# A change to a kernel

A Trainium2 kernel in Tile for eight cores. Each change is traced through the code before it is run; then its result is given, and at the end why.

## The inputs

From the reference program:

~~~python
D_MODEL = 1024
BATCH = 1
SEQ = 512
DEPTH = 2
SSD_HEADS = 16
SSD_HEAD_DIM = 64
SSD_INNER = SSD_HEADS * SSD_HEAD_DIM
SSD_GROUPS = 2
SSD_STATE = 128
SSD_CONV = 4
SSD_CHUNK = 128
SSD_CONV_CH = SSD_INNER + 2 * SSD_GROUPS * SSD_STATE
SB_HEADS = 16
SB_HEAD_DIM = 64
SB_INNER = SB_HEADS * SB_HEAD_DIM
SB_BLOCK = 128
HY_SPLITS = [SSD_INNER, SSD_INNER + SSD_CONV_CH, SSD_INNER + SSD_CONV_CH + SSD_HEADS,
             SSD_INNER + SSD_CONV_CH + SSD_HEADS + SB_INNER,
             SSD_INNER + SSD_CONV_CH + SSD_HEADS + 2 * SB_INNER]
HY_IN_COLS = SSD_INNER + SSD_CONV_CH + SSD_HEADS + 3 * SB_INNER
HY_MIX = SSD_INNER + SB_INNER
ML_HEADS = 8
ML_QK_DIM = 64
ML_V_DIM = 128
ML_QK = ML_HEADS * ML_QK_DIM
ML_V = ML_HEADS * ML_V_DIM
ML_CHUNK = 128
ML_GATE_CAP = 15.0
ML_SPLITS = [ML_QK, 2 * ML_QK, 2 * ML_QK + ML_V, 2 * ML_QK + 2 * ML_V,
             2 * ML_QK + 2 * ML_V + ML_HEADS]
ML_IN_COLS = 2 * ML_QK + 2 * ML_V + 2 * ML_HEADS
D_FF = 2816
~~~

The reference program's inputs, by name, type and shape, before any split over the cores:

~~~text
x: bfloat16 [1, 512, 1024]
norm_w: bfloat16 [2, 2, 1024]
hy_in_w: bfloat16 [1, 1024, 5648]
ssd_conv_w: bfloat16 [1, 4, 1536]
ssd_conv_b: bfloat16 [1, 1536]
ssd_dt_bias: bfloat16 [1, 16]
ssd_a_log: bfloat16 [1, 16]
ssd_d: bfloat16 [1, 16]
ssd_norm_w: bfloat16 [1, 1024]
sb_q_norm_w: bfloat16 [1, 64]
sb_k_norm_w: bfloat16 [1, 64]
hy_out_w: bfloat16 [1, 2048, 1024]
ml_in_w: bfloat16 [1, 1024, 3088]
ml_i_b: bfloat16 [1, 8]
ml_f_b: bfloat16 [1, 8]
ml_norm_w: bfloat16 [1, 1024]
ml_out_w: bfloat16 [1, 1024, 1024]
ffn_up_w: bfloat16 [2, 1024, 5632]
ffn_conv_w: bfloat16 [2, 3, 5632]
ffn_conv_b: bfloat16 [2, 5632]
ffn_down_w: bfloat16 [2, 2816, 1024]
~~~

## The kernel

This version passes the check below. Parts that the changes do not touch are left out, as marked.

~~~python
from concourse import mybir
import concourse.bass as bass
A = mybir.ActivationFunctionType
O = mybir.AluOpType
BF = mybir.dt.bfloat16
F32 = mybir.dt.float32
S8 = ("core_a", "core_b", "hbm")
NEG = -1e30
G8 = [list(range(8))]
UNITS = [[[(0, 0, 0, 256), (1, 256, 128, 128)]],
         [[(2, 0, 256, 256), (3, 256, 384, 128)], [(0, 0, 256, 256), (1, 256, 256, 256)]]]
AG = "R p f -> S p R f"
# ... lines 13 to 25 left out
def kernel(tc, ins, outs):
    nc = tc.nc
    V, P, T, SP, G = nc.vector, nc.scalar, nc.tensor, nc.sync, nc.gpsimd
    out = outs[0]
    x = ins["x"][0]
    def after(later, earlier, cls=mybir.DependencyClass.NoSync):
        tc.add_manual_dep(later.ins, earlier.ins.name, mybir.DependencyInfo(cls, mybir.DependencyReason.DATA), reason="order")
    with tc.sbuf_pool(name="cst", bufs=1) as cst, tc.sbuf_pool(name="wts", bufs=1) as wts, \
# ... lines 34 to 39 left out
        def wb():
            return wbp.tile([128, 512], BF, name="wb", tag="wb")
        P.preload_act_table_set("natural_log_exp_and_others")
        eG = [[big.tile([128, 8, 256], BF, name=f"eG{j}{H}") for H in range(2)] for j in range(3)]
        xt = [eG[2][H][:].rearrange("p r f -> p (r f)").rearrange("p (t c) -> p t c", t=2) for H in range(2)]
        for H in range(2):
# ... lines 46 to 48 left out
        pr3 = cst.tile([6, 128], BF, name="pr3")
        prc = cst.tile([4, 3, 128], BF, name="prc")
        prb = cst.tile([1, 3, 128], BF, name="prb")
        prf = cst.tile([8, 2, 352], BF, name="prf")
# ... lines 53 to 76 left out
        wB = hload(2, (pid // 4) * 128 + 2048)
        wC = hload(3, (pid // 4) * 128 + 2304)
        wxs = hload(4, pid * 128 + 1024)
        wz = hload(5, pid * 128)
        fcw, fcb = ins["ffn_conv_w"], ins["ffn_conv_b"]
        for l in range(2):
            SP.dma_start(out=prf[0:6, l, :], in_=fcw[l].rearrange("t (g c) -> (t g) c", g=2)[:, bass.ds(pid * 352, 352)])
            SP.dma_start(out=prf[6:8, l, :], in_=fcb[l].rearrange("(g c) -> g c", g=2)[:, bass.ds(pid * 352, 352)])
        SP.dma_start(out=pr3[0:1, :], in_=ins["ssd_norm_w"][:, :])
        SP.dma_start(out=pr3[1:2, :], in_=ins["ml_norm_w"][:, :])
        SP.dma_start(out=pr3[2:6, :], in_=nw[:, bass.ds(pid * 128, 128)])
# ... lines 88 to 93 left out
        def load_ffn(l):
            if l == 0:
                u = wts.tile([128, 8, 2, 352], BF, name=f"wup{l}")
            else:
                u = hyt[:].rearrange("p i f -> p (i f)")[:, 0:5632].rearrange("p (k g c) -> p k g c", k=8, g=2)
            src = ins["ffn_up_w"][l].rearrange("(k p) c -> p k c", p=128)
            r = []
            for gv in range(2):
                r.append(SP.dma_start(out=u[:, :, gv, :], in_=src[:, :, bass.ds(pid * 352 + 2816 * gv, 352)]))
            d = wts.tile([128, 8, 3, 128], BF, name=f"wdn{l}")
            ds_ = ins["ffn_down_w"][l].rearrange("(r q) c -> q r c", q=352)
            for j in range(3):
                n = 128 if j < 2 else 96
                r.append(SP.dma_start(out=d[0:n, :, j, :], in_=ds_[j * 128:j * 128 + n, :, :]))
            return u, d, r
        def load_ml():
            mlw = ins["ml_in_w"][0].rearrange("(k p) c -> p k c", p=128)
            r = []
            wvg = wts.tile([128, 8, 130], BF, name="wvg")
            r.append(wload("", pid * 128 + 1024, 128, mlw, dst=wvg[:, :, 0:128])[1])
            r.append(wload("", pid + 3072, 1, mlw, dst=wvg[:, :, 128:129])[1])
            r.append(wload("", pid + 3080, 1, mlw, dst=wvg[:, :, 129:130])[1])
            wqk = wts.tile([128, 8, 128], BF, name="wqk")
            r.append(wload("", pid * 64, 64, mlw, dst=wqk[:, :, 0:64])[1])
            r.append(wload("", pid * 64 + 512, 64, mlw, dst=wqk[:, :, 64:128])[1])
            wo, d = wload("wo", pid * 128 + 2048, 128, mlw)
            r.append(d)
            wml = wts.tile([128, 8, 128], BF, name="wml")
            r.append(SP.dma_start(out=wml[:], in_=ins["ml_out_w"][0].rearrange("(k p) c -> p k c", p=128)))
            return wvg, wqk, wo, wml, r
        def const(name, fill, dt, sel=None):
            c = cst.tile([128, 128], dt, name=name)
            G.memset(c[:], fill)
            if sel:
                pat, cm, op, f = sel
                G.affine_select(out=c[:], in_=c[:], pattern=[[pat, 128]], compare_op=op, fill=f, base=0, channel_multiplier=cm)
# ... lines 130 to 133 left out
        G.memset(blk[:], 0.0)
        G.memset(blk[0:64, 0:64], 1.0)
        G.memset(blk[64:128, 64:128], 1.0)
        eps = cst.tile([128, 1], F32, name="eps")
        G.memset(eps[:], 1e-6)
        halfr = cst.tile([1, 256], BF, name="halfr")
        G.memset(halfr[:], 0.5)
        mhalf = cst.tile([128, 2], F32, name="mhalf")
        G.memset(mhalf[:], -0.5)
        for i, nm in ((0, "sb_q_norm_w"), (1, "sb_k_norm_w")):
            G.dma_start(out=pr1[i:i + 1, :].rearrange("o (h c) -> o h c", h=2), in_=ins[nm][0:1, :].unsqueeze(1).to_broadcast([1, 2, 64]))
        for i, nm in ((0, "ssd_dt_bias"), (2, "ssd_a_log"), (4, "ssd_d"), (6, "ml_i_b"), (7, "ml_f_b")):
            G.dma_start(out=hrow[:, i:i + (2 if i < 6 else 1)], in_=ins[nm][0:1, :])
# ... lines 147 to 153 left out
        def params(rows, n, nm, w=128, behind=None):
            p = ps(BF, (128, 64))
            i = T.transpose(p[0:w, 0:n], rows, ident[0:n, 0:n])
            if behind is not None:
                after(i, behind)
            r = cst.tile([128, n], F32, name=nm)
            V.tensor_copy(r[0:w, :], p[0:w, 0:n])
            return r
        prm0 = params(pr0[:], 8, "prm0")
# ... lines 163 to 169 left out
        eSt = [big.tile([8, 4, 256], BF, name=f"eSt{H}") for H in range(2)]
        eY = eSB
        shared = [*eSB, *eSSD, *eHa, *eHb, *eSt] + [eG[j][H] for j in range(3) for H in range(2)]
        for H in range(2):
            ss = wk.tile([128, 2], F32, name="ss")
            P.activation(eG[0][H][:].rearrange("p r f -> p (r f)")[:, 0:1024], xt[H][:, 0, :], A.Square, accum_out=ss[:, 0:1])
            V.scalar_tensor_tensor(out=eG[1][H][:].rearrange("p r f -> p (r f)")[:, 0:1024], in0=xt[H][:, 1, :], scalar=1.0, in1=xt[H][:, 1, :], op0=O.mult, op1=O.mult, accum_out=ss[:, 1:2])
            l1 = wk.tile([128, 2], F32, name="l1")
            P.activation(l1[:], ss[:], A.Ln, scale=1.0 / 1024, bias=eps[:])
            rs = wk.tile([128, 2], F32, name="rs1")
            P.activation(rs[:], l1[:], A.Exp, scale=-0.5)
            for tt in range(2):
                t = 2 * H + tt
                xn = eHa[H][:].rearrange("p r f -> p (r f)")[:, tt * 1024:(tt + 1) * 1024]
                V.tensor_scalar(out=xn, in0=xt[H][:, tt, :], scalar1=rs[:, tt:tt + 1], scalar2=None, op0=O.mult)
# ... lines 185 to 188 left out
                                in1=prm0[:, 0:5].unsqueeze(2).to_broadcast([128, 5, 128]), op=O.mult)
                for k in range(5, 8):
                    P.activation(xnT[:, k, t * 128:(t + 1) * 128], p[:, k, :], A.Copy, scale=prm0[:, k:k + 1])
        with tc.manual_schedule(engines={mybir.EngineType.PE, mybir.EngineType.Activation, mybir.EngineType.DVE, mybir.EngineType.Pool}), \
                tc.collective(replica_groups=G8, shared_outs=[e[:] for e in shared], sems=36) as cc:
            sems = list(cc.sems)
            def bcast(dst, src, pat=AG):
                s = sems.pop(0)
                cc.remote_dma_broadcast_einops(dst, src, remote_sem=s, repeat=pat)
                cc.wait_inc(s, 16, acquire=[dst])
            def stats_sq(src):
                sq = wb()
                P.activation(sq[:, 0:256], src, A.Square)
                return sq
            def stats(H, slot, src):
                stats_row(H, slot, stats_sq(src))
            def stats_row(H, slot, sq):
                p = ps()
                T.matmul(p[0:1, 0:256], ones[:, 0:1], sq[:, 0:256], start=True, stop=True)
# ... lines 208 to 213 stand in the diff
                    T.matmul(p[:, tt:tt + 1], eSt[H][:, slot, tt * 128:(tt + 1) * 128], ones[0:8, 0:1], start=True, stop=True)
                ms = wk.tile([128, 2], F32, name="ms", bufs=4)
                V.tensor_scalar(out=ms[:], in0=p[:, 0:2], scalar1=1.0 / 1024, scalar2=1e-6, op0=O.mult, op1=O.add)
                rc = wk.tile([128, 2], F32, name="rc", bufs=4)
                G.tensor_tensor(out=rc[:], in0=ms[:], in1=mhalf[:], op=O.pow)
                return rc
            def rstd_p2(rc):
                d = wk.tile([128, 2, 128], BF, name="rsd")
                for tt in range(2):
                    V.tensor_scalar(out=d[:, tt, :], in0=ident[:], scalar1=rc[:, tt:tt + 1], scalar2=None, op0=O.mult)
                return d
            def rstd_p3(d):
# ... lines 226 to 232 stand in the diff
                P.activation(ln[:], ap, A.Ln, scale=scale, bias=eps[:])
                rs = wf() if dt == F32 else wb()
                i = P.activation(rs[:], ln[:], A.Exp, scale=-0.5)
                return rs, i
            prm = params(pr1[:], 2, "prm")
            pconv = [params(prc[:, n, :], 4, f"pconv{n}") for n in range(3)]
            qws = cst.tile([128, 1], F32, name="qws")
            V.tensor_scalar(out=qws[:], in0=prm[:, 0:1], scalar1=0.125, scalar2=None, op0=O.mult)
            diags = big.tile([128, 12, 128], BF, name="diags")
            for i in (4, 5, 6, 7, 8, 9, 10, 11, 0, 1, 2, 3):
                V.tensor_scalar(out=diags[:, i, :], in0=ident[:], scalar1=pconv[i // 4][:, i % 4:i % 4 + 1], scalar2=0.5, op0=O.mult, op1=O.mult)
            last_proj = [None]
            def projT(w, parts=1):
                p = ps()
                for H in range(parts):
                    cs = slice(512 // parts * H, 512 // parts * (H + 1))
                    for k in range(8):
                        last_proj[0] = T.matmul(p[:, cs], w[:, k, :], xnT[:, k, cs], start=(k == 0), stop=(k == 7))
                return p
            hbf = cst.tile([128, 8], F32, name="hbf")
            aneg = cst.tile([128, 2], F32, name="aneg")
# ... lines 254 to 266 stand in the diff
                return o, i
            def v_half(hf):
                p = ps(F32, (128, 2, 256))
                for tt in range(2):
                    t = hf * 2 + tt
                    for k in range(8):
                        T.matmul(p[:, tt, 0:130], xnT[:, k, t * 128:(t + 1) * 128], wvd[:, k, :], start=(k == 0), stop=(k == 7))
                V.tensor_copy(v[:, 2 * hf:2 * hf + 2, :], p[:, :, 0:128])
# ... lines 275 to 284 stand in the diff
            for h in range(2):
# ... lines 286 to 294 stand in the diff
                V.memset(u[:, 0:3], 0.0)
            def projH(w, H):
                p = ps()
                for k in range(8):
                    T.matmul(p[:, 0:256], w[:, k, :], xnT[:, k, 256 * H:256 * H + 256], start=(k == 0), stop=(k == 7))
                return p
            def u_in(i, H, p):
                V.tensor_copy(us[i][:, 3 + 256 * H:259 + 256 * H], p[:, 0:256])
            def conv_mm(i, H):
                p2 = ps()
                for tap in range(4):
                    T.matmul(p2[:, 0:256], diags[:, 4 * i + tap, :], us[i][:, 256 * H + tap:256 * H + tap + 256], start=(tap == 0), stop=False)
                T.matmul(p2[:, 0:256], prb[:, i, :], halfr[:], start=False, stop=True)
                return p2
            def conv_silu(i, H, p2):
                t = wf()
                P.activation(t[:, 0:256], p2[:, 0:256], A.Tanh)
                V.scalar_tensor_tensor(out=[xsT, BT, CT][i][:, 256 * H:256 * H + 256], in0=t[:, 0:256], scalar=1.0, in1=p2[:, 0:256], op0=O.add, op1=O.mult)
            def z_silu(H, p):
# ... lines 314 to 337 stand in the diff
            da = wk.tile([128, 4, 2], F32, name="da")
            V.tensor_tensor(out=da[:], in0=dt_[:], in1=aneg[:].unsqueeze(1).to_broadcast([128, 4, 2]), op=O.mult)
            pre = wk.tile([128, 4, 2], F32, name="pre")
            V.memset(pre[:, 0, :], 0.0)
            for t in range(1, 4):
                V.tensor_tensor(out=pre[:, t, :], in0=pre[:, t - 1, :], in1=da[:, t - 1, :], op=O.add)
            def cum(zp, unit, sps, fresh):
                first = fresh
                for i, off, t0, n in unit:
                    T.matmul(zp[:, off:off + n], Lneg[:], sps[i][0], start=first, stop=False, skip_group_check=True)
                    first = False
                    for j in range(i + 1, 4):
                        if j in sps:
                            ap, tj, nj = sps[j]
                            T.matmul(zp[:, off + tj - t0:off + tj - t0 + nj], negones[:], ap, start=False, stop=True, skip_group_check=True)
            def sb_logits(H, h):
                hs = slice(64 * h, 64 * h + 64)
                res, sps = [], {}
                for unit in UNITS[H]:
                    zp = ps()
                    N = sum(u[3] for u in unit)
                    for idx, (i, off, t0, n) in enumerate(unit):
                        T.matmul(zp[:, off:off + n], kT[hs, i * 128:(i + 1) * 128], qT[hs, t0:t0 + n], start=(idx == 0), stop=False, skip_group_check=True)
                    for i, off, t0, n in unit:
                        if t0 == i * 128:
                            T.matmul(zp[:, off:off + 128], ident[:], negmask[:], start=False, stop=True, skip_group_check=True)
                    spf = wf()
                    ip = P.activation(spf[:, 0:N], zp[:, 0:N], A.Softplus)
                    after(ip, last_nle)
                    sp_ins.append(ip)
                    sp = wb()
# ... lines 369 to 379 stand in the diff
                    if zp is None:
                        zp = ps()
                        cum(zp, unit, sps, True)
                        V.tensor_tensor(out=d[:, 0:N], in0=zp[:, 0:N], in1=d[:, 0:N], op=O.add)
                    else:
                        cum(zp, unit, sps, False)
                        V.tensor_tensor(out=d[:, 0:N], in0=zp[:, 0:N], in1=d[:, 0:N], op=O.subtract)
            def sb_exp(H, h, order):
                ws = []
                for unit, N, zp, d in lg[H, h][0]:
                    w = wb()
                    i = P.activation(w[:, 0:N], d[:, 0:N], A.Exp)
                    for o in order:
                        after(i, o)
                    ws.append((unit, w))
                return ws, i
            def sb_mm(H, h, ysb, ws):
                hs = slice(64 * h, 64 * h + 64)
                first = True
                for unit, w in ws:
                    for i, off, t0, n in reversed(unit):
# ... lines 401 to 415 left out
            def dec_diag(H):
                d = wf()[:].rearrange("p (h t n) -> p h t n", h=2, t=2)
                G.tensor_tensor(out=d[:], in0=identf[:].unsqueeze(1).unsqueeze(1).to_broadcast([128, 2, 2, 128]),
# ... lines 419 to 427 left out
            def dec_exp(H, ui, row, rm):
                pair = []
                for h in range(2):
                    dc = wf()
                    for i, off, t0, n in UNITS[H][ui]:
                        c0 = h * 256 + t0 - 256 * H
                        o = off
                        if t0 == i * 128:
                            P.activation(dc[:, off:off + 128], rm[:, c0:c0 + 128], A.Exp, bias=nA[:, h, i:i + 1])
                            c0, o, n = c0 + 128, off + 128, n - 128
                        if n > 0:
                            P.activation(dc[:, o:o + n], row[:, c0:c0 + n], A.Exp, bias=nA[:, h, i:i + 1])
                    pair.append(dc)
                return pair
            def ssd_cb(H, ui):
                p = ps()
                for i, off, t0, n in UNITS[H][ui]:
                    T.matmul(p[:, off:off + n], BT[:, i * 128:(i + 1) * 128], CT[:, t0:t0 + n], start=True, stop=True)
                return p
            def ssd_m(H, ui, p, dec):
                N = sum(u[3] for u in UNITS[H][ui])
                ms = []
                for h in range(2):
                    m = wb()
                    V.tensor_tensor(out=m[:, 0:N], in0=p[:, 0:N], in1=dec[ui][h][:, 0:N], op=O.mult)
                    ms.append(m)
                return ms
            def ssd_mm(H, ui, yss, ms):
                for h in range(2):
                    hs = slice(64 * h, 64 * h + 64)
                    for idx, (i, off, t0, n) in enumerate(UNITS[H][ui]):
                        c0 = t0 - 256 * H
                        T.matmul(yss[hs, c0:c0 + n], xdt[:, i, hs], ms[h][:, off:off + n], start=(ui == 0 and idx == 0), stop=True, skip_group_check=True)
            def ssd_send(H, yss):
                cs = slice(256 * H, 256 * H + 256)
                yv = wf()
                V.scalar_tensor_tensor(out=yv[:, 0:256], in0=xsT[:, cs], scalar=dcol[:], in1=yss[:, 0:256], op0=O.mult, op1=O.add)
                V.scalar_tensor_tensor(out=yv[:, 0:256], in0=yv[:, 0:256], scalar=0.5, in1=zs[:, cs], op0=O.mult, op1=O.mult)
                yb = big.tile([128, 256], BF, name=f"yssb{H}")
                V.tensor_scalar(out=yb[:], in0=yv[:, 0:256], scalar1=pc(0), scalar2=None, op0=O.mult)
# ... lines 468 to 474 stand in the diff
                V.tensor_scalar(out=hb_[:, 0:256], in0=h[:], scalar1=pc(ncol), scalar2=None, op0=O.mult)
                bcast(eH[idx][H][:], hb_[:, 0:256])
                return stats_sq(h[:])
            def send_h(H, idx, slot, h, ncol):
                stats_row(H, slot, send_h1(H, idx, h, ncol))
            def out0_B(H):
                pB = ps()
                for tt in range(2):
                    T.matmul(pB[:, tt * 128:(tt + 1) * 128], xown[:, 2 * H + tt, :], ident[:], start=(tt == 0), stop=False, skip_group_check=True)
                for r in range(8):
                    T.matmul(pB[:, 0:256], why[:, 8 + r, :], eSB[H][:, r, :], start=False, stop=(r == 7), skip_group_check=True)
                return pB
            def out0_A(H):
                pA = ps()
                for r in range(8):
                    T.matmul(pA[:, 0:256], why[:, r, :], eSSD[H][:, r, :], start=(r == 0), stop=(r == 7))
                return pA
            def out0_add(H, pA, pB, rs):
                h0[H] = h = big.tile([128, 256], F32, name=f"hres{H}")
                tmp = wf()
                V.tensor_tensor(out=tmp[:, 0:256], in0=pA[:, 0:256], in1=rs, op=O.mult)
                V.tensor_tensor(out=h[:], in0=pB[:, 0:256], in1=tmp[:, 0:256], op=O.add)
                return send_h1(H, 0, h, 3)
            class Ffn:
# ... lines 499 to 501 left out
                def r1(s):
                    s.rcol = rstd_p1(s.H, s.slot)
                def r2(s):
                    s.d = rstd_p2(s.rcol)
                def r3(s):
                    s.rs = rstd_p3(s.d)
# ... lines 508 to 516 left out
                def ev(s, j):
                    H, u, p = s.H, uf[j], s.p[j]
                    n = 128 if j < 2 else 96
                    V.tensor_tensor(out=u[0:n, :, 2 + 256 * H:258 + 256 * H], in0=p[0:n], in1=s.rs[0:n, :].unsqueeze(1).to_broadcast([n, 2, 256]), op=O.mult)
                def vv(s, j):
# ... lines 522 to 525 left out
                    P.activation(vv, u[0:n, 1, 256 * H:256 * H + 256], A.Identity, scale=pv[0:n, 1:2], bias=pv[0:n, 7:8])
# ... lines 527 to 534 left out
                def gb(s, j):
                    H, l = s.H, s.l
                    n = 128 if j < 2 else 96
                    c, vv, pm = s.c[j], s.v[j], prmf[l][j]
                    sg = wf()[0:n, 0:256]
                    gb = wb()
                    P.activation(sg, c[0:n, 0:256], A.Tanh, scale=0.5, bias=prmh[l][j][0:n, 6:7])
# ... lines 542 to 550 left out
            def add_res(H, p, old, nm, dt=F32):
                h = big.tile([128, 256], dt, name=f"{nm}{H}")
# ... lines 553 to 555 left out
            G.memset(vx[:, :, 128:129], 1.0)
            zeros = cst.tile([128, 256], F32, name="zeros")
            G.memset(zeros[:], 0.0)
# ... lines 559 to 561 left out
            mact = P.activation
            class Ml:
# ... lines 564 to 566 left out
                def rstd(s):
                    s.rc = rstd_p1(s.H, s.slot)
                def r2(s):
                    s.d = rstd_p2(s.rc)
                def r3(s):
                    s.rs = rstd_p3(s.d)
                def proj(s):
                    H, e, rc = s.H, s.e, s.rc
                    s.pv = p = ps(F32, (128, 2, 256))
                    for tt in range(2):
                        for k in range(8):
                            T.matmul(p[:, tt, 0:130], e[:, k, tt * 128:(tt + 1) * 128], wvg[:, k, :], start=(k == 0), stop=(k == 7))
                def vx(s):
                    for tt in range(2):
                        P.activation(vx[:, 2 * s.H + tt, 0:128], s.pv[:, tt, 0:128], A.Copy, scale=s.rc[:, tt:tt + 1])
                def g1(s):
# ... lines 583 to 586 left out
                    if s.H == 0:
                        mact(gt[:], gt[:], A.Tanh, scale=1.0 / 15.0)
                        return
                    V.tensor_scalar(out=gt[:], in0=gt[:], scalar1=500.0, scalar2=None, op0=O.min)
                    mact(gt[:], gt[:], A.Exp, scale=2.0 / 15.0)
                def g2(s):
# ... lines 593 to 601 left out
                    mact(lf[:], cap[:, :, 1], A.Exp, scale=-1.0)
                def g3(s):
                    mact(s.lf[:], s.lf[:], A.Ln, bias=1.0)
                def qk(s):
                    H, e = s.H, s.e
                    s.pqk = p = ps()
                    for k in range(8):
                        T.matmul(p[:, 0:256], wqk[:, k, :], e[:, k, :], start=(k == 0), stop=(k == 7))
                def mqk(s, i):
                    if i == 0:
                        s.mq = mq = wk.tile([64, 256], BF, name="mq")
                        V.scalar_tensor_tensor(out=mq[:], in0=s.pqk[0:64, 0:256], scalar=0.125, in1=s.rs[0:64, :], op0=O.mult, op1=O.mult)
                    else:
                        V.tensor_tensor(out=mk[:, 256 * s.H:256 * s.H + 256], in0=s.pqk[64:128, 0:256], in1=s.rs[64:128, :], op=O.mult)
                def ol(s):
                    H, e = s.H, s.e
                    s.po = po = ps()
                    for k in range(8):
                        T.matmul(po[:, 0:256], wo[:, k, :], e[:, k, :], start=(k == 0), stop=(k == 7))
                def oev(s):
                    s.og = big.tile([128, 256], F32, name=f"og{s.H}")
# ... lines 623 to 629 stand in the diff
                    if s.H == 0:
                        V.tensor_scalar(out=s.og[:], in0=s.og[:], scalar1=1e18, scalar2=None, op0=O.min)
                    else:
                        V.tensor_scalar(out=s.og[:], in0=s.og[:], scalar1=1.0, scalar2=0.5, op0=O.add, op1=O.mult)
                def ogate3(s):
                    mact(s.og[:], s.og[:], A.Ln, bias=1.0)
                    mact(s.og[:], s.og[:], A.Exp, scale=-1.0)
                def c1(s):
                    H, lf, ts = s.H, s.lf, s.ts
                    pre = wk.tile([128, 3], F32, name="prel")
                    if H == 0:
                        V.memset(pre[:, 0:1], 0.0)
                    else:
                        V.tensor_copy(pre[:, 0:1], carry["sum"])
                    for tt in range(2):
                        V.tensor_tensor(out=pre[:, tt + 1:tt + 2], in0=pre[:, tt:tt + 1], in1=lf[:, tt:tt + 1], op=O.add)
                    carry["sum"] = pre[:, 2:3]
                    pb = ps()
                    T.matmul(pb[:, 0:2], U[:], lf[:], start=True, stop=False)
# ... lines 649 to 660 left out
                def c2(s):
# ... lines 662 to 666 left out
                    V.tensor_tensor(out=md, in0=Mrow[:].rearrange("p (t n) -> p t n", t=2),
                                    in1=maskA[:].unsqueeze(1).to_broadcast([128, 2, 128]), op=O.subtract)
# ... lines 669 to 672 left out
                    V.tensor_tensor(out=emt[:], in0=s.nB[:], in1=pm[:, 0:2], op=O.subtract)
                    s.md = md
                def c2b(s):
                    for ui in range(len(UNITS[s.H])):
                        s.dec(ui)
                    mact(s.emt[:], s.emt[:], A.Exp)
                def dec(s, ui):
# ... lines 680 to 682 left out
                    for unit in UNITS[H][ui:ui + 1]:
                        dc = wf()
                        for i, off, t0, n in unit:
                            c0 = t0 - 256 * H
                            o = off
                            if t0 == i * 128:
                                mact(dc[:, off:off + 128], md[:, c0 // 128, :], A.Exp, scale=-1.0, bias=ucol[:, i:i + 1])
                                c0, o, n = c0 + 128, off + 128, n - 128
                            if n > 0:
                                mact(dc[:, o:o + n], Mrow[:, c0:c0 + n], A.Exp, scale=-1.0, bias=ucol[:, i:i + 1])
                        s.decs.append(dc)
                def sc(s):
                    H = s.H
                    s.psc = []
                    for ui, unit in enumerate(UNITS[H]):
                        p = ps()
                        s.psc.append(p)
                        for i, off, t0, n in unit:
                            c0 = t0 - 256 * H
                            T.matmul(p[:, off:off + n], mk[:, i * 128:(i + 1) * 128], s.mq[:, c0:c0 + n], start=True, stop=True)
                def scx(s):
                    s.sws = {}
                    for ui, unit in enumerate(UNITS[s.H]):
                        p = s.psc[ui]
                        N = sum(u[3] for u in unit)
                        m = wb()
                        V.tensor_tensor(out=m[:, 0:N], in0=p[:, 0:N], in1=s.decs[ui][:, 0:N], op=O.mult)
                        for i, off, t0, n in unit:
                            s.sws[i] = (m, off, t0)
                def nm(s):
# ... lines 713 to 721 left out
                def nm2(s):
# ... lines 723 to 725 left out
                    mact(den[:], num[:, :, 128], A.Abs)
                    for tt in range(2):
                        jk = wk.tile([128, 128], BF, name="jk")
                        mact(jk[:], num[:, tt, 0:128], A.Square, accum_out=ssn[:, tt:tt + 1])
# ... lines 730 to 734 left out
                    if H == 0:
                        mact(r2[:], r2[:], A.Ln, scale=1.0 / 128, bias=eps[:])
                        mact(r2[:], r2[:], A.Exp, scale=-0.5)
                    else:
                        V.tensor_scalar(out=r2[:], in0=r2[:], scalar1=1.0 / 128, scalar2=1e-6, op0=O.mult, op1=O.add)
                        G.tensor_tensor(out=r2[:], in0=r2[:], in1=mhalf[:], op=O.pow)
# ... lines 741 to 746 left out
                def tr(s):
# ... lines 748 to 751 left out
                    V.scalar_tensor_tensor(out=ym[:], in0=p[:], scalar=pc(1), in1=s.og[:, 0:256], op0=O.mult, op1=O.mult)
                    bcast(eY[s.H][:], ym[:])
            def out1(H):
                p = ps()
                for r in range(8):
                    T.matmul(p[:, 0:256], wml[:, r, :], eY[H][:, r, :], start=(r == 0), stop=(r == 7))
# ... lines 758 to 767 left out
            def fin1(H, p):
                h3 = add_res(H, p, h2[H], "h3", BF)
                p = ps(BF, (128, 256))
                for tt in range(2):
                    T.transpose(p[:, tt * 128:(tt + 1) * 128], h3[:, tt * 128:(tt + 1) * 128], ident[:])
                ob = big.tile([128, 2, 128], BF, name=f"ob{H}")
                V.tensor_copy(ob[:].rearrange("p t c -> p (t c)"), p[:])
                dst = eO[H][:].rearrange("p r f -> p (r f)").rearrange("p (t r c) -> p t r c", t=2, r=8)
                bcast(dst, ob[:], "R p t c -> S p t R c")
                for tt in range(2):
                    (SP if tt == 0 or H == 0 else P).dma_start(out=o4[:, 2 * H + tt, :], in_=dst[:, tt, :, :].rearrange("p r c -> p (r c)"))
            def pc(i):
                return prm3[:, i:i + 1]
            xdt = big.tile([128, 4, 128], BF, name="xdt")
            def xd(H):
                xp = ps(BF, (128, 2, 128))
                for tt in range(2):
                    T.transpose(xp[:, tt, :], xsT[:, (2 * H + tt) * 128:(2 * H + tt + 1) * 128], ident[:])
                return xp
            def xd2(H, xp):
                V.tensor_tensor(out=xdt[:, 2 * H:2 * H + 2, :].rearrange("p t (h d) -> p t h d", h=2), in0=xp[:].rearrange("p t (h d) -> p t h d", h=2),
                                in1=dt_[:, 2 * H:2 * H + 2, :].unsqueeze(3).to_broadcast([128, 2, 2, 64]), op=O.mult)
# ... lines 790 to 860 stand in the diff
            stats_row(0, 1, sq0)
            sb_send(1, ysb)
            decs[1, 1] = dec_exp(1, 1, *rowsB)
            z_silu(1, pz1)
            cbB = ssd_cb(1, 0)
            cbB1 = ssd_cb(1, 1)
            xp = xd(1)
            xd2(1, xp)
            msB = ssd_m(1, 0, cbB, {0: decs[1, 0]})
            yss = ps()
            ssd_mm(1, 0, yss, msB)
            msB1 = ssd_m(1, 1, cbB1, {1: decs[1, 1]})
            uf = [big.tile([128, 2, 514], BF, name=f"uf{j}") for j in range(3)]
            for j in range(3):
                V.memset(uf[j][:, :, 0:2], 0.0)
            a, b = Ffn(0, 0, 0, 1), Ffn(1, 0, 0, 1)
            a.r1()
            a.up(0)
# ... lines 879 to 884 stand in the diff
            a.up(1, (0,))
            stats_row(1, 0, sqB)
            a.vv(0)
            a.up(1, (1,))
            a.ev(1)
            a.cm(0)
            pBB = out0_B(1)
            a.gb(0)
            a.vv(1)
            a.up(2)
            a.ev(2)
            r_ = rstd_p1(1, 0)
            pA = out0_A(1)
            a.cm(1)
            a.gb(1)
            r_ = rstd_p2(r_)
            a.vv(2)
            r_ = rstd_p3(r_)
            sq0 = out0_add(1, pA, pBB, r_)
            a.cm(2)
            stats_row(1, 1, sq0)
# ... lines 906 to 913 left out
            sq = fin0(0, a.pd)
            b.r3()
            b.up(0, (1,))
            b.ev(0)
            stats_row(0, 2, sq)
            b.vv(0)
            b.up(1)
            b.ev(1)
            b.cm(0)
            b.gb(0)
            b.vv(1)
            b.up(2, (0,))
            ma.rstd()
            b.up(2, (1,))
            b.cm(1)
            b.gb(1)
            b.ev(2)
            ma.proj()
            b.vv(2)
            b.cm(2)
            ma.r2()
            ma.g1()
# ... lines 936 to 941 stand in the diff
            ma.qk()
            ma.mqk(0)
            ma.vx()
            b.down(1)
            ma.c1()
            ma.mqk(1)
            b.down(2)
            ma.c1b()
            ma.ol()
            sq = fin0(1, b.pd)
            ma.c2()
            ma.oev()
            ma.sc()
            ma.c2b()
            stats_row(1, 2, sq)
            ma.ogate()
            ma.scx()
            ma.nm()
# ... lines 960 to 973 left out
            P.preload_act_table_set("exp_and_others")
# ... lines 975 to 979 left out
            sq = out1b(0, po1)
            mb.ol()
            mb.c2()
            stats_row(0, 3, sq)
# ... lines 984 to 987 left out
            mact(mb.emt[:], mb.emt[:], A.Exp)
# ... lines 989 to 991 left out
            mb.nm()
# ... lines 993 to 1007 left out
            sq = out1b(1, po1)
# ... lines 1009 to 1011 left out
            stats_row(1, 3, sq)
# ... lines 1013 to 1046 left out
~~~

## The check

Each version is built for the chip and then run in the instruction-level simulator with its race detector on. The run must end, and the outputs must be finite and agree with the reference within bounds. A version can fail by a data race, a semaphore race, a deadlock, NaN or inf, wrong values, a read of memory that it has not written, or a refusal by the build. The simulator fills memory that was never written with NaN and refuses most reads of bytes that still belong to an earlier tile. Tile gives a tile its slot at its first write; tiles of one tag take their slots in the order in which the code first writes them, while other ready work may be reordered; a deadlock over slots is found when the kernel is built. The race detector takes semaphore waits and drains, with what follows from them, as order. Queue order serves between TensorE's matmuls and transposes, except in the row-tile case below; on another engine it does not order a compute instruction's write after an earlier compute instruction's read, whatever the distance. It also counts as data races, when nothing orders them, two engines on one PSUM bank and 32-partition quadrant, reads included; two matmuls from different row tiles of one tiling mode into one bank and quadrant; and two Pool instructions in which different Q7 cores both read or both write the same 16 partitions, the cores being counted from each operand's start partition. A wait on an engine's compute instruction covers its earlier compute instructions. Most reads of SBUF or PSUM bytes last written under another tensor's name are refused, padding included.

## Change 1, to the kernel above

~~~diff
--- before.py
+++ after.py
@@ -208,6 +208,7 @@
                 row = wk.tile([1, 256], BF, name="row")
                 P.activation(row[:], p[0:1, 0:256], A.Copy)
                 bcast(eSt[H][:, slot, :], row[:], "R p f -> S (R p) f")
+            rs_last = [None]
             def rstd_p1(H, slot):
                 p = ps()
                 for tt in range(2):
@@ -226,7 +227,7 @@
                 p2 = ps()
                 T.matmul(p2[:, 0:256], ones[:], d[:].rearrange("p t n -> p (t n)"), start=True, stop=True)
                 rs = wk.tile([128, 256], BF, name="rs", bufs=2)
-                P.activation(rs[:], p2[:, 0:256], A.Copy)
+                rs_last[0] = P.activation(rs[:], p2[:, 0:256], A.Copy)
                 return rs[:]
             def rsqrt(ap, scale, dt):
                 ln = wf()
@@ -254,13 +255,11 @@
             dcol = cst.tile([128, 1], F32, name="dcol")
             v = big.tile([128, 4, 128], BF, name="v")
             dtr = wk.tile([128, 4, 2], F32, name="dtr")
-            def qk_sq(p):
-                sq = wb()
-                P.activation(sq[:], p[:], A.Square)
-                return sq
-            def qk_norm(p, sq, col, nm):
+            def qk_ms(sq):
                 p2 = ps()
                 T.matmul(p2[:], blk[:], sq[:], start=True, stop=True)
+                return p2
+            def qk_norm(p, p2, col, nm):
                 rs, i = rsqrt(p2[:], 1.0 / 64, F32)
                 o = big.tile([128, 512], BF, name=nm)
                 V.scalar_tensor_tensor(out=o[:], in0=p[:], scalar=col, in1=rs[:], op0=O.mult, op1=O.mult)
@@ -275,10 +274,12 @@
                 V.tensor_tensor(out=dtr[:, 2 * hf:2 * hf + 2, :], in0=p[:, :, 128:130],
                                 in1=hbf[:, 0:2].unsqueeze(1).to_broadcast([128, 2, 2]), op=O.add)
             pq = projT(wq, 2)
-            sq_q = qk_sq(pq)
+            sq_q = wb()
+            P.activation(sq_q[:], pq[:], A.Square)
             pk = projT(wkk, 2)
-            qT, _ = qk_norm(pq, sq_q, qws[:], "qT")
-            sq_k = qk_sq(pk)
+            sq_k = wb()
+            P.activation(sq_k[:], pk[:], A.Square)
+            p2q = qk_ms(sq_q)
             pb_ = ps()
             T.matmul(pb_[:, 0:8], ones[0:1, :], hrow[:], start=True, stop=True)
             V.tensor_copy(hbf[:], pb_[:, 0:8])
@@ -286,9 +287,10 @@
                 V.tensor_copy(dcol[64 * h:64 * h + 64, :], hbf[64 * h:64 * h + 64, 4 + h:5 + h])
             i_an = P.activation(aneg[:], hbf[:, 2:4], A.Exp)
             V.tensor_scalar(out=aneg[:], in0=aneg[:], scalar1=-1.0, scalar2=None, op0=O.mult)
+            qT, _ = qk_norm(pq, p2q, qws[:], "qT")
             v_half(0)
-            kT, last_nle = qk_norm(pk, sq_k, prm[:, 1:2], "kT")
-            after(last_nle, i_an)
+            p2k = qk_ms(sq_k)
+            kT, last_nle = qk_norm(pk, p2k, prm[:, 1:2], "kT")
             v_half(1)
             us = [big.tile([128, 515], BF, name=f"u{i}") for i in range(3)]
             for u in us:
@@ -314,24 +316,27 @@
                 t = wf()
                 P.activation(t[:, 0:256], p[:, 0:256], A.Tanh, scale=0.5)
                 V.scalar_tensor_tensor(out=zs[:, 256 * H:256 * H + 256], in0=t[:, 0:256], scalar=1.0, in1=p[:, 0:256], op0=O.add, op1=O.mult)
-            def ffn_params(l, eng):
+            def ffn_rows(l):
+                prmf[l] = [params(prf[:, l, j * 128:j * 128 + (128 if j < 2 else 96)], 8, f"prmf{l}{j}", 128 if j < 2 else 96) for j in range(3)]
                 prmh[l] = []
-                prmf[l] = [params(prf[:, l, j * 128:j * 128 + (128 if j < 2 else 96)], 8, f"prmf{l}{j}", 128 if j < 2 else 96) for j in range(3)]
                 for j in range(3):
                     r = cst.tile([128, 8], F32, name=f"prmh{l}{j}")
                     n = 128 if j < 2 else 96
                     V.tensor_scalar(out=r[0:n], in0=prmf[l][j][0:n], scalar1=0.5, scalar2=None, op0=O.mult)
                     prmh[l].append(r)
+            def ffn_diags(l, eng):
                 dgf[l] = dgt if l == 0 else xnb[:, 0:9, :]
                 for j in range(3):
                     n = 128 if j < 2 else 96
                     for i in range(3):
                         eng.tensor_scalar(out=dgf[l][0:n, i * 3 + j, 0:n], in0=ident[0:n, 0:n], scalar1=prmf[l][j][0:n, 2 * i:2 * i + 1], scalar2=None, op0=O.mult)
             prmf, prmh, dgf = {}, {}, {}
-            ffn_params(0, V)
+            ffn_rows(0)
+            ffn_rows(1)
+            prm3 = params(pr3[:], 6, "prm3")
+            ffn_diags(0, G)
             BT, CT, xsT, zs = [big.tile([128, 512], BF, name=nm) for nm in ("BT", "CT", "xsT", "zs")]
-            u_in(1, 0, projH(wB, 0))
-            u_in(2, 0, projH(wC, 0))
+            pB0 = projH(wB, 0)
             dt_ = wk.tile([128, 4, 2], F32, name="dt_")
             sp_ins = [P.activation(dt_[:], dtr[:], A.Softplus)]
             after(sp_ins[0], last_nle)
@@ -369,11 +374,13 @@
                     G.tensor_copy(sp[:, 0:N], spf[:, 0:N])
                     for i, off, t0, n in unit:
                         sps[i] = (sp[:, off:off + n], t0, n)
-                    if H == 1:
-                        V.tensor_tensor(out=spf[:, 0:N], in0=zp[:, 0:N], in1=spf[:, 0:N], op=O.subtract)
-                        zp = None
-                    res.append((unit, N, zp, spf))
+                    res.append([unit, N, zp, spf])
                 return res, sps
+            def sb_sub(H, h):
+                for r in lg[H, h][0]:
+                    unit, N, zp, spf = r
+                    V.tensor_tensor(out=spf[:, 0:N], in0=zp[:, 0:N], in1=spf[:, 0:N], op=O.subtract)
+                    r[2] = None
             def sb_cum(H, h):
                 res, sps = lg[H, h]
                 for unit, N, zp, d in res:
@@ -468,7 +475,6 @@
                 bcast(eSSD[H][:], yb[:])
                 return yv[:, 0:256]
             wup0, wdn0, ffn0_loads = load_ffn(0)
-            wvg, wqk, wo, wml, ml_loads = load_ml()
             wup, wdn = [wup0], [wdn0]
             def send_h1(H, idx, h, ncol):
                 hb_ = wb()
@@ -623,7 +629,7 @@
                     V.tensor_tensor(out=s.og[:, 0:256], in0=s.po[:, 0:256], in1=s.rs, op=O.mult)
                 def ogate(s):
                     if s.H == 0:
-                        mact(s.og[:], s.og[:], A.Exp, scale=-1.0)
+                        gate(ffn1_loads[2:5], mact(s.og[:], s.og[:], A.Exp, scale=-1.0))
                     else:
                         mact(s.og[:], s.og[:], A.Tanh, scale=0.5)
                 def ogate2(s):
@@ -790,71 +796,79 @@
             lg, decs = {}, {}
             lg[0, 0] = sb_logits(0, 0)
             lg[0, 1] = sb_logits(0, 1)
+            u_in(1, 0, pB0)
+            lg[1, 0] = sb_logits(1, 0)
             dt_cum()
             ddA = dec_diag(0)
-            lg[1, 0] = sb_logits(1, 0)
-            pxA = projH(wxs, 0)
+            sb_sub(1, 0)
+            pC0 = projH(wC, 0)
             lg[1, 1] = sb_logits(1, 1)
             P.preload_act_table_set("exp_and_others")
             ddB = dec_diag(1)
+            u_in(2, 0, pC0)
             sb_cum(0, 0)
             sb_cum(0, 1)
+            sb_sub(1, 1)
+            cB = conv_mm(1, 0)
+            pxA = projH(wxs, 0)
+            wA0, _ = sb_exp(0, 0, [])
             u_in(0, 0, pxA)
-            cB = conv_mm(1, 0)
+            wA1, _ = sb_exp(0, 1, [])
+            conv_silu(1, 0, cB)
             rowsA = dec_rows(ddA)
-            wA0, _ = sb_exp(0, 0, [])
-            wA1, _ = sb_exp(0, 1, [])
             cC = conv_mm(2, 0)
-            conv_silu(1, 0, cB)
             cX = conv_mm(0, 0)
             conv_silu(2, 0, cC)
             decs[0, 0] = dec_exp(0, 0, *rowsA)
+            conv_silu(0, 0, cX)
             ysb = ps()
             sb_mm(0, 0, ysb, wA0)
             sb_mm(0, 1, ysb, wA1)
+            cbA = ssd_cb(0, 0)
+            pzA = projH(wz, 0)
             sb_send(0, ysb)
-            pzA = projH(wz, 0)
-            conv_silu(0, 0, cX)
-            cbA = ssd_cb(0, 0)
+            xp = xd(0)
             msA = ssd_m(0, 0, cbA, {0: decs[0, 0]})
+            xd2(0, xp)
             pB1 = projH(wB, 1)
             z_silu(0, pzA)
-            xp = xd(0)
-            xd2(0, xp)
-            u_in(1, 1, pB1)
             yss = ps()
             ssd_mm(0, 0, yss, msA)
             pC1 = projH(wC, 1)
-            prm3 = params(pr3[:], 6, "prm3")
             yvA = ssd_send(0, yss)
             sqA = stats_sq(yvA)
+            u_in(1, 1, pB1)
             u_in(2, 1, pC1)
             pX1 = projH(wxs, 1)
             stats_row(0, 0, sqA)
+            sb_cum(1, 0)
             u_in(0, 1, pX1)
-            sb_cum(1, 0)
+            wB0, _ = sb_exp(1, 0, [])
+            out0_B_A = out0_B(0)
             cB = conv_mm(1, 1)
-            cC = conv_mm(2, 1)
-            wB0, _ = sb_exp(1, 0, [])
+            r_ = rstd_p1(0, 0)
+            pA = out0_A(0)
             conv_silu(1, 1, cB)
-            conv_silu(2, 1, cC)
             sb_cum(1, 1)
-            out0_B_A = out0_B(0)
+            r_ = rstd_p2(r_)
+            r_ = rstd_p3(r_)
+            sq0 = out0_add(0, pA, out0_B_A, r_)
             wB1, _ = sb_exp(1, 1, [])
             rowsB = dec_rows(ddB)
+            stats_row(0, 1, sq0)
+            cC = conv_mm(2, 1)
             cX = conv_mm(0, 1)
-            r_ = rstd_p1(0, 0)
-            pA = out0_A(0)
+            conv_silu(2, 1, cC)
             conv_silu(0, 1, cX)
-            r_ = rstd_p2(r_)
             decs[1, 0] = dec_exp(1, 0, *rowsB)
-            r_ = rstd_p3(r_)
-            sq0 = out0_add(0, pA, out0_B_A, r_)
             pz1 = projH(wz, 1)
-            wup1, wdn1, _ = load_ffn(1)
+            wvg, wqk, wo, wml, ml_loads = load_ml()
+            wup1, wdn1, ffn1_loads = load_ffn(1)
             wup.append(wup1)
             wdn.append(wdn1)
-            ffn_params(1, V)
+            def gate(loads, i):
+                for d in loads:
+                    after(d, i, mybir.DependencyClass.Sync)
             ysb = ps()
             sb_mm(1, 0, ysb, wB0)
             sb_mm(1, 1, ysb, wB1)
@@ -879,6 +893,7 @@
             ssd_mm(1, 1, yss, msB1)
             a.r2()
             a.r3()
+            gate(ml_loads, rs_last[0])
             yvB = ssd_send(1, yss)
             sqB = stats_sq(yvB)
             a.ev(0)
@@ -936,6 +951,8 @@
             ma.g2()
             b.gb(2)
             ma.r3()
+            gate(ffn1_loads[0:2], rs_last[0])
+            ffn_diags(1, G)
             P.preload_act_table_set("natural_log_exp_and_others")
             ma.g3()
             b.down(0)
~~~

### Trace

**Step 1. The diff, hunk by hunk.**
- 208 and 226: `rs_last` records the ACT copy in `rstd_p3`.
- 254 to 289: `qk_sq` is inlined and `qk_ms` split out. Tag wb holds `sq_q` and `sq_k`; PSUM holds `p2q` and `p2k`. `after(last_nle, i_an)` goes.
- 314: `ffn_params` becomes `ffn_rows` and `ffn_diags`. Both layers' rows and `prm3` come early, layer 0 diagonals move to Pool, and `pB0` is held.
- 369: entries become lists; the subtraction moves to `sb_sub`.
- 468: `load_ml()` goes from here and returns after `pz1`.
- 623: `ogate` gates `ffn1_loads[2:5]`.
- 790 to 860: the first phase is reordered, `stats_row(0, 1, sq0)` is added, and `gate` is defined.
- 879 and 936: `ml_loads` and `ffn1_loads[0:2]` are gated; layer 1 diagonals go to Pool.

**Step 2. q and k norms.**
Is `sq_q` overwritten before use? It is a wb tile of its own, read by `T.matmul(p2[:], blk[:], sq[:], ...)` in `qk_ms`, so two wb slots are live. Later code holds six `sp` tiles at once, so two fit. PSUM holds pq, pk, p2q and pb_: four banks. `hbf` is written before `v_half(0)` reads `hbf[:, 0:2]`. `i_an` now precedes `last_nle` on the manually ordered ACT queue, which replaces the removed edge.

**Step 3. Parameters and Pool diagonals.**
`prmf[l]` comes from `params`, written for rows 0:n, and the diagonal reads `prmf[l][j][0:n, 2 * i:2 * i + 1]`: written before read. Operands are ident, an fp32 column and an SBUF output, so no PSUM reaches Pool. Every operand starts at partition 0, so each Q7 core keeps its own 16 partitions for n = 128 and n = 96. `prm3` is made before any `pc()` call is traced. Layer 1 diagonals enter `xnb[:, 0:9, :]`; the printed xnT readers end with `pz1`, earlier in the code.

**Step 4. List entries and `sb_sub`.**
For H=0 no `sb_sub` is called, so zp survives and `sb_cum` takes the else branch. For H=1, `sb_sub(1, 0)` sets `r[2] = None` on both units, and `sb_cum(1, 0)` allocates a fresh zp. Could the in-place subtraction beat Pool's `G.tensor_copy(sp[:, 0:N], spf[:, 0:N])`? Both name spf, so Tile orders the write after the read. `sb_sub(1, 1)` also precedes `sb_cum(1, 1)`.

**Step 5. Slots in the new order.**
PSUM: pB0, zp00 and zp01 are three; after `u_in(1, 0, pB0)`, the two H=1 units give four. `sb_sub(1, 0)` drops that to two; pC0 and two more give five. The V reads come in order and free them. Later out0_B_A, cB, the rstd tile, pA and two cum tiles make six, with eight banks on the chip.
wf: six spf, ddA and ddB make eight, as the old order also required; the first conv `t` comes after two exps have released spf tiles. wb: wA0, wA1 and four sp make six, a count already reached. The bodies of `dt_cum` and `dec_rows`, and the `ps` and `wf` definitions, are left out. No printed cycle appears.

**Step 6. Conv and SSD order.**
`u_in(2, 0, pC0)` precedes `conv_mm(2, 0)`, and `u_in(0, 0, pxA)` precedes `conv_mm(0, 0)`. H=0 taps reach column 3+255=258 and H=1 writes begin at 259. `xd(0)` follows `conv_silu(0, 0, cX)`, and `z_silu(0, pzA)` precedes `ssd_send`. All sources are written.

**Step 7. Gates.**
Can a load wait on something that needs it? ML loads wait on `a.r3`; that needs slot 1 statistics and no ML weight. `ffn1_loads[0:2]` wait on `ma.r3`, which needs slot 2. `ffn1_loads[2:5]` wait on ogate's Exp, which needs `wo`, an ML load gated earlier. `load_ffn` returns 2+3=5 entries, so `[2:5]` is its three down loads. `manual_schedule` does not name SP. The engine `wload` issues from is left out. The `hyt` overwrite follows `pz1` in the code. No cycle is visible.

**Step 8. `stats_row(0, 1, sq0)`.**
Was it moved or duplicated? The 790 hunk covers old lines 790 to 860 and ends with `sb_mm(1, 1, ysb, wB1)`. Old line 861, printed after the marker, is `stats_row(0, 1, sq0)`, followed by `sb_send(1, ysb)`. The next hunk is `-879,6 +893,7`; the offset 6+8=14 matches 893-879, so nothing was removed between. The call therefore runs twice.

Semaphores: per half there are sb, ssd, four stats, three h sends, the ML send and the final one (11), plus presumably three gate sends in each of two layers, 17 in all. Two halves make 34, so 35 fits `sems=36`, though the gate sends' lines are left out. Each call pops its own semaphore, so counts do not mix.

Values: the second row repeats the first, and `sq0` stays live under Tile. The first reader, `a.r1()`, comes after both waits, so it sees a complete slot.

**Step 9. Are the two broadcasts ordered at the receiver?**
Both write `eSt[0][:, 1, :]`. Core A's first and second DMA each write row A of slot 1 on core X. Between them A runs `cc.wait_inc(s, 16, acquire=[dst])`, which counts arrivals at A. It does not say that A's own write has landed at X: that arrival raises X's semaphore, which X waits on.

Could a reply from X supply the order? Between the two calls A does cC, cX, conv_silu, dec_exp, `pz1` and `sb_mm`; none consumes data X sent after its first slot 1 wait. The rewritten buffers `eY = eSB` and `eG` do have exchanges between their writes.

The source `row` is a new tile from `wk`, whose depth is left out; a wait inside the broadcast for the first's landing at X could order them. The Trainium skill's page "DMA: Bandwidth & Descriptors" says two DMAs on one engine or queue are unordered without the first one's completion semaphore. No printed line waits on that at the sender. This is a write after write that nothing printed orders.

**Step 10. Weighing.**
The other places close on printed lines. The duplicated statistics broadcast is the one exposed access: its values agree, but the two remote writes lack a printed order. If the broadcast's own tracking makes the second wait for the first to land on the other cores, the version would pass. The forecast is a data race on `eSt[0]` slot 1, held with moderate confidence.

Verdict before the run: it fails with a data race (chance of passing: 45 in 100).

### Result

The version failed with a data race.

~~~text
concourse.bass_interp.WorkerRaceCondition: Worker process crashed during simulation: 1 (exit code 1), 3 (exit code 1), 4 (exit code 1), 5 (exit code 1), 6 (exit code 1), 7 (exit code 1), 8 (exit code 1)
Worker 1 raised bass_rust.RaceCondition: Multi-core race on eSt0_219: prior op issued by core 1, current op issued by core 1 (detected on core 0)
WRITE(eSt0_219) without proper synchronization with prior op WRITE(eSt0_219) that updates collective_4_88 to 4, but this WRITE only waited on collective_4_88 >= 0.
Prior Instruction I-839 :  PL RemoteDMABroadcastHostgenTriggerAnt wait:S[Activation_88]>=54 out=[dt.bfloat16@eSt0_219_set+256:[[1024, 8], [1, 256]]] in=[dt.bfloat16@row_837_set:[[256, 1], [1, 256]]] contiguous_bytes=512 remote_sem=105 remote_sem_name=collective_4_88 local_sem_update=SyncUpdate(sync_type='semaphore', id=158, ant_name='DMAHOSTGEN1_88', update_mode='sem-add-imm', update_value=16, update_reg=None) src_stride_d=0 src_stride_i=0 src_stride_j=0 dst_stride_s=262144 dst_stride_i=0 dst_stride_j=0 dim_i=1 dim_j=1 dst_shared=False cce=0 cce_dtype=0 replica_group_size=8 port_peer_only=Fals [cut]
Current Instruction I-906 :  PL RemoteDMABroadcastHostgenTriggerAnt wait:S[Activation_88]>=63 out=[dt.bfloat16@eSt0_219_set+256:[[1024, 8], [1, 256]]] in=[dt.bfloat16@row_904_set:[[256, 1], [1, 256]]] contiguous_bytes=512 remote_sem=106 remote_sem_name=collective_5_88 local_sem_update=SyncUpdate(sync_type='semaphore', id=159, ant_name='DMAHOSTGEN2_88', update_mode='sem-add-imm', update_value=16, update_reg=None) src_stride_d=0 src_stride_i=0 src_stride_j=0 dst_stride_s=262144 dst_stride_i=0 dst_stride_j=0 dim_i=1 dim_j=1 dst_shared=False cce=0 cce_dtype=0 replica_group_size=8 port_peer_only=Fa [cut]
Prior Instruction Traceback:
File "kernel.py", line 858, in kernel
stats_row(0, 1, sq0)
File "kernel.py", line 210, in stats_row
bcast(eSt[H][:, slot, :], row[:], "R p f -> S (R p) f")
File "kernel.py", line 197, in bcast
cc.remote_dma_bro
~~~

## Trying a fix

Step 9 found it: I-839 and I-906, both from core 1, write `eSt0` at +256, slot 1, and I-906 waits on `collective_4_88` only for 0. One send must go. Dropping the old call before `sb_send(1, ysb)` keeps the change's earlier statistics; no other printed call repeats.

~~~diff
--- before.py
+++ after.py
@@ -873,5 +873,4 @@
             sb_mm(1, 0, ysb, wB0)
             sb_mm(1, 1, ysb, wB1)
-            stats_row(0, 1, sq0)
             sb_send(1, ysb)
             decs[1, 1] = dec_exp(1, 1, *rowsB)
~~~

Slot 1 of `eSt[0]` is now written by one broadcast, whose arrival `a.r1()` waits for through `acquire`. The early call has its source, `sq0`, ready. The patch uses one semaphore, one PSUM tile and one row less, so it adds no slot demand. The remaining risk is a later fault that the abort hid, above all the gated loads or the layer 1 diagonals on Pool in `xnb`; the build's acceptance already speaks against a slot deadlock. Chance of passing: 80 in 100.

The patched version passed the check.

The patched version passed, so the surviving call after `rowsB` is enough and the late one was not needed; it was not run on a chip. The patch removes the reported race, since one write to the slot remains, and gives up neither an overlap nor a part of the change. Deleting the early call would also leave one write, but would take back part of the change. The gates and the Pool diagonals passed only together with the rest.

## Why change 1 failed

The rule that decides the case comes from the message and the meaning of `cc.wait_inc`: a second push to a remote slice, made by another call, must be ordered after the first has landed, for instance by something the receiver sends after it has waited for the arrival, and a declared arrival at the core's own copy does not say that its write has landed at the receiver. Before the change the slot had one push, so no order was needed.

On a chip only the checker objects: both sends compute their row from the same `sq0`, carry equal bytes from separate `row` tiles, and the reader in `a.r1()` waits for both counts (not run).

The trace in hindsight. The forecast before the run was right. Step 8 decided it by the hunk offset, which shows that the old call survived, and step 9 named the unordered pair. The message fits the order of the sends: sb, ssd, stats, h, then slot 1 stats is index 4, and the repeat is index 5, if the left-out body of `sb_send` holds one broadcast.

Step 9 is false in "A runs `cc.wait_inc`": by default it executes nothing and only declares a count. Its conclusion holds.

The result settles the doubt of steps 9 and 10 about a wait inside the broadcast: whatever the second send waited for, it did not cover the first's landing on core 0, for which it waited on `collective_4_88` only for 0. Step 5 rested on left-out `ps` and `wf` depths, step 7 on `wload`'s engine, step 8 on the unseen gate sends and step 3 on how `xnb` relates to `xnT`; the patched version passes with those parts unchanged.

To carry over. When a diff moves a remote broadcast earlier, check by the hunk offsets that the old call is gone; where two calls push to one remote slice, the second must be ordered after the first has landed there, for instance by a reply that the receiver sends after it has waited for the arrival, and `wait_inc` on the sender's own copy does not give that order.
